# A change to a kernel

A Trainium2 kernel in Tile. Each change is traced through the code before it is run; then its result is given, and at the end why.

## The inputs

From the reference program:

~~~python
D_MODEL = 2048
BATCH = 1
SEQ = 256
DEPTH = 1
BLK = 128
EPS = 1e-6
NEG = -1e30
TINY = 1e-30
FORCE = 1e4
A_DILATIONS = (1, 4, 16)
A_WINDOWS = (128, 512, 2048)
A_GROUPS = 3
A_HEADS = 4
A_HD = 128
B_HEADS = 16
B_KV = 2
B_REP = B_HEADS // B_KV
B_HD = 64
CMP_LEN = 32
CMP_STRIDE = 16
CMP_HIDDEN = 128
SLC_LEN = 64
N_SEL = 16
WIN = 512
N_BRANCH = 2
X_HEADS = 4
X_HD = 128
N_MEM = 256
PEER_HEADS = 8
PEER_DK = 256
N_KEYS = 128
N_EXPERTS = N_KEYS * N_KEYS
PEER_TOPK = 16
PEER_V_SCALE = 0.25
A_QKV_COLS = 3 * A_GROUPS * A_HEADS * A_HD
B_Q_COLS = B_HEADS * B_HD
B_KV_COLS = 3 * 2 * B_KV * B_HD
B_GATE_COLS = B_HEADS * 3
MERGE_COLS = N_BRANCH * D_MODEL
IN_COLS = A_QKV_COLS + B_Q_COLS + B_KV_COLS + B_GATE_COLS + MERGE_COLS
SPLITS = [A_QKV_COLS, A_QKV_COLS + B_Q_COLS, A_QKV_COLS + B_Q_COLS + B_KV_COLS, A_QKV_COLS + B_Q_COLS + B_KV_COLS + B_GATE_COLS]
kernel_name = 'hybrid_dilated_nsa_peer_block'
_drawn_inputs = setup_inputs
def setup_inputs(seed: int = 0) -> dict:
    key = jax.random.key(seed)
    ks = jax.random.split(key, 25)
    L, D = DEPTH, D_MODEL
    def nrm(k, shape, scale):
        return jax.random.normal(k, shape, jnp.float32) * scale
    def gain(k, shape):
        return 1.0 + 0.01 * jax.random.normal(k, shape, jnp.float32)
    return {
        'x': nrm(ks[0], (BATCH, SEQ, D), 1.0),
        'mem': nrm(ks[1], (BATCH, N_MEM, D), 1.0),
        'norm_mix': gain(ks[2], (L, D)),
        'w_in': nrm(ks[3], (L, D, IN_COLS), D ** -0.5),
        'w_cmp_k1': nrm(ks[4], (L, CMP_LEN * B_HD, CMP_HIDDEN), (CMP_LEN * B_HD) ** -0.5),
        'w_cmp_k2': nrm(ks[5], (L, CMP_HIDDEN, B_HD), CMP_HIDDEN ** -0.5),
        'pe_cmp_k': nrm(ks[6], (L, CMP_LEN, B_HD), 0.1),
        'w_cmp_v1': nrm(ks[7], (L, CMP_LEN * B_HD, CMP_HIDDEN), (CMP_LEN * B_HD) ** -0.5),
        'w_cmp_v2': nrm(ks[8], (L, CMP_HIDDEN, B_HD), CMP_HIDDEN ** -0.5),
        'pe_cmp_v': nrm(ks[9], (L, CMP_LEN, B_HD), 0.1),
        'w_up_a': nrm(ks[10], (L, A_HEADS * A_HD, D), (A_HEADS * A_HD) ** -0.5),
        'w_up_b': nrm(ks[11], (L, B_HEADS * B_HD, D), (B_HEADS * B_HD) ** -0.5),
        'w_out': nrm(ks[12], (L, D, D), D ** -0.5),
        'norm_x': gain(ks[13], (L, D)),
        'norm_mem': gain(ks[14], (L, D)),
        'w_xq': nrm(ks[15], (L, D, X_HEADS * X_HD), D ** -0.5),
        'w_xkv': nrm(ks[16], (L, D, 2 * X_HEADS * X_HD), D ** -0.5),
        'w_xo': nrm(ks[17], (L, X_HEADS * X_HD, D), (X_HEADS * X_HD) ** -0.5),
        'norm_ffn': gain(ks[18], (L, D)),
        'w_pq': nrm(ks[19], (L, D, PEER_HEADS * PEER_DK), D ** -0.5),
        'sub_keys1': nrm(ks[20], (L, N_KEYS, PEER_DK // 2), (PEER_DK // 2) ** -0.5),
        'sub_keys2': nrm(ks[21], (L, N_KEYS, PEER_DK // 2), (PEER_DK // 2) ** -0.5),
        'expert_u': nrm(ks[22], (L, N_EXPERTS, D), D ** -0.5),
        'expert_v': nrm(ks[23], (L, N_EXPERTS, D), PEER_V_SCALE),
        'norm_final': gain(ks[24], (D,)),
    }
def setup_inputs(seed=0):
    import zlib
    import numpy as np
    out = dict(_drawn_inputs(seed))
    spreads = {}
    factors = {'norm_mix': 5.828,
     'pe_cmp_k': 8.0,
     'norm_x': 8.0,
     'norm_mem': 8.0,
     'norm_ffn': 34.336,
     'norm_final': 32.179}
    for name, (base, spread) in spreads.items():
        noise = np.random.default_rng([zlib.crc32(name.encode()), seed]).standard_normal(out[name].shape)
        drawn = base * np.exp(spread * noise) if base else spread * noise
        out[name] = __import__('jax').numpy.asarray(drawn.astype(out[name].dtype))
    for name, factor in factors.items():
        out[name] = (out[name] * factor).astype(out[name].dtype)
    return out
~~~

## The kernel

This version passes the check below. Parts that the changes do not touch are left out, as marked.

~~~python
from contextlib import ExitStack, contextmanager
import numpy as np
import concourse.bacc as _bacc
import concourse.bass as bass
import concourse.tile as tile
from concourse import mybir
from concourse.bass_utils import run_bass_kernel_spmd
F32 = mybir.dt.float32
R = mybir.dt.float32r
U32 = mybir.dt.uint32
AF = mybir.ActivationFunctionType
ALU = mybir.AluOpType
AX = mybir.AxisListType
PSUM = bass.MemoryType.PSUM
D = 2048
T = 256
KT = D // 128
EPS = 1e-6
NEG = -1e30
TINY = 1e-30
DIL = (1, 4, 16)
XSCALE = 128.0 ** -0.5
BSCALE = 0.125
A_SLOPES = [float(np.float32(2.0 ** (-8.0 * (i + 1) / 12))) for i in range(12)]
B_SLOPES = [float(np.float32(2.0 ** (-8.0 * (i + 1) / 16))) for i in range(16)]
ROW_NAMES = ("norm_mix", "norm_x", "norm_mem", "norm_ffn")
NA = 160
GROUPS = ((192, 64, 2), (160, 32, 4))
NE1 = 76
NPF = 7
GA = 4
LAG = 3
RATE = 0.415
SYNC = mybir.DependencyInfo(mybir.DependencyClass.Sync, mybir.DependencyReason.DATA)
class Ctx:
    pass
class Banks:
    def __init__(self, pool, tags):
        self.pool, self.tags, self.n = pool, tags, 0
    def tile(self, shape, dt, name):
        self.n += 1
        return self.pool.tile(shape, dt, name=name, tag=self.tags[(self.n - 1) % len(self.tags)])
def drain(gen):
    for _ in gen:
        pass
def setup(tc, I, out):
    c = Ctx()
    c.tc, c.nc, c.I, c.out = tc, tc.nc, I, out
    nc = c.nc
    c.guards = []
    def pool(name, bufs=1, space=None, side=None):
        kw = {}
        if space is not None:
            kw["space"] = space
        if side is not None:
            kw["side"] = side
        g = tc.tile_pool(name=name, bufs=bufs, **kw)
        return g, g.__enter__()
    c.pool = pool
    c.g_const, c.cp = pool("const")
    c.g_raw, c.rawp = pool("raw", 3)
    c.g_hl, c.hlp = pool("hl", 4)
    c.g_rp, c.rp = pool("rp")
    c.g_pp, c.pp = pool("ps", 1, PSUM)
# ... lines 65 to 68 left out
    c.ident = c.cp.tile([128, 128], F32, name="ident")
    nc.sync.dma_start(c.ident[:], I["cst"][:, 0:128])
    c.gains = c.cp.tile([128, 4, KT], F32, name="gains")
    nc.scalar.dma_start(c.gains[:], I["gains"])
    c.iota = c.cp.tile([128, 128], F32, name="iota")
    nc.gpsimd.dma_start(c.iota[:], I["cst"][:, 128:256])
    c.mhalf = c.cp.tile([128, 2], F32, name="mhalf")
    nc.gpsimd.memset(c.mhalf[:], -0.5)
    return c
def rpage(c, shape, name):
    tag = c.rfree.pop(0)
    t = c.rp.tile(shape, R, name=name, tag=tag)
    return t, tag
def tick(c):
    c.n_tick += c.rate
    if c.n_tick < 1:
        return
    c.n_tick -= 1
    for g in list(c.bg):
        try:
            with tc_after(c, [c.last_sub, c.last_mm, c.last_act]):
                next(g)
            return
        except StopIteration:
            c.bg.remove(g)
def pipeline(items):
    depth = max(len(i) for i in items)
    for t in range(len(items) + depth - 1):
        for s in reversed(range(depth)):
            i = t - s
            if 0 <= i < len(items) and s < len(items[i]):
                items[i][s]()
        yield
def finish_bg(c):
    while c.bg:
        drain(c.bg.pop(0))
def split_unit(c, src, cols=512, raw=None, hl=None):
    nc = c.nc
    if raw is None:
        raw = c.rawp.tile([128, 2, 512], F32, name="raw", tag="raw")
    nc.sync.dma_start(raw[:, :, :cols], src)
    res = []
    for k in range(2):
        if hl is None:
            h = c.hlp.tile([128, 512], R, name="wh")
            l = c.hlp.tile([128, 512], R, name="wl")
# ... lines 115 to 120 left out
def proj_tok(c, unit, nk, X, evac, cols=512):
    nc = c.nc
    ps = [c.pj.tile([128, 512], F32, name="pj") for _ in range(2)]
# ... lines 124 to 136 left out
    for hf in range(2):
        evac(hf, ps[hf])
def first_x(c, X):
    c.xz = c.cp.tile([128, 512], R, name="xz")
    c.nc.scalar.copy(c.xz[:, 0:256], X(0)[0].bitcast(F32))
    c.nc.scalar.activation(c.xz[:, 256:512], c.ident[:, 0:1].to_broadcast([128, 256]), AF.Copy, scale=0.0)
def proj_col(c, unit, nk, X, evac, step, pre=None, mid=None):
    nc = c.nc
    ps = [c.pj.tile([128, 2, 256], F32, name="pj") for _ in range(2)]
# ... lines 146 to 166 left out
    for i in range(2):
        evac(i, ps[i])
def sumsq(c, ss, hf, nb, x, tmp):
    nc = c.nc
    if hf == 0:
        nc.scalar.activation(tmp[:, 0, :], x, AF.Square, accum_out=ss[:, hf, nb:nb + 1])
    else:
        nc.vector.scalar_tensor_tensor(tmp[:, 1, :], x, 1.0, x, ALU.mult, ALU.mult,
                                       accum_out=ss[:, hf, nb:nb + 1])
def rstd_of(c, ss, name):
    nc = c.nc
    ms = c.cp.tile([128, 2], F32, name=name + "_ms", tag="ms", bufs=2)
    rs = c.cp.tile([128, 2], F32, name=name + "_rs", tag="rs", bufs=2)
    nc.vector.reduce_sum(ms[:], ss[:], axis=AX.X)
    nc.vector.tensor_scalar(ms[:], ms[:], 1.0 / D, EPS, ALU.mult, ALU.add)
    nc.gpsimd.tensor_tensor(rs[:], ms[:], c.mhalf[:], op=ALU.pow)
    return rs
def rstd_row(c, rs, psp, pstag, name):
    nc = c.nc
    ps = psp.tile([128, 512], F32, name=pstag)
    for hf in range(2):
        nc.tensor.matmul(ps[:, hf * 128:hf * 128 + 128], rs[:, hf:hf + 1].to_broadcast([128, 128]), c.ident[:],
                         start=True, stop=True)
    row = c.cp.tile([128, 256], F32, name=name, tag="rsrow", bufs=2)
    nc.scalar.copy(row[:], ps[:, 0:256])
    return row
@contextmanager
def tc_after(c, insts):
    with ExitStack() as st:
        for i in insts:
            st.enter_context(c.tc.issue_after(i))
        yield
def new_ss(c, name):
    return c.cp.tile([128, 2, 4], F32, name=name, tag="ss", bufs=2)
def gain_T(c, src, dst, gi, nb, psp, pstag, qs=(0, 1)):
    nc = c.nc
    for q in qs:
        ps = psp.tile([128, 2, 256], F32, name=pstag)
# ... lines 205 to 215 left out
def split_ps(c, h, l, ps):
    c.nc.scalar.copy(h, ps)
    c.nc.vector.tensor_sub(l, ps, h.bitcast(F32))
def phase1(c):
    nc, I, pool = c.nc, c.I, c.pool
# ... lines 221 to 223 left out
    def page(shape, name, dt=F32):
        p, tag = free.pop(0)
        return p.tile(shape, dt, name=name, tag=tag), (p, tag)
    scp, trp, pvp = Banks(c.pp, ["s0", "s1"]), Banks(c.pp, ["tr"]), Banks(c.pp, ["pv"])
    cst = I["cst"]
    tmp, tmp_s = page([128, 2, 512], "sqtmp")
    xs = [page([128, 2, 512], f"x{nb}") for nb in range(4)]
    for nb in range(4):
        for hf in range(2):
# ... lines 233 to 235 left out
    N = lambda kt: (nT[kt // 4][0][0][:, kt % 4, :], nT[kt // 4][1][0][:, kt % 4, :])
# ... lines 237 to 240 left out
    def x_T(nb):
        stats["last"] = gain_T(c, lambda hf: xsrc(hf, nb), N, 0, nb, turns, "tx")
    def ahead(u):
        if u in (1, 3, 5):
            x_T((u + 1) // 2)
        if u == 6:
            with tc_after(c, stats["last"]):
                for nb in range(4):
                    for hf in range(2):
                        sumsq(c, ss, hf, nb, xsrc(hf, nb), tmp)
            stats["rs"] = rstd_of(c, ss, "n0")
        if u == 7:
            stats["row"] = rstd_row(c, stats["rs"], trp, "tr", "row0")
# ... lines 254 to 257 left out
    aq, ak, av = [], [], []
    def to_cols(t, row):
        def f(i, ps):
            nc.vector.tensor_mul(t[:, 2 * i:2 * i + 2, :], ps[:], row[:, None, :].to_broadcast([128, 2, 256]))
        return f
# ... lines 263 to 266 left out
    free.extend(s for _, s in xs)
    for g in range(3):
        ak.append(page([128, 4, 256], f"ak{g}"))
    for g in range(3):
        av.append(page([128, 2, 512], f"av{g}"))
    def to_tok(t, rs):
        def f(hf, ps):
            nc.scalar.activation(t[:, hf, :], ps[:], AF.Copy, scale=rs[:, hf:hf + 1])
        return f
    mem = [page([128, 2, 512], f"mem{nb}") for nb in range(4)]
    mT = [(page([128, 4, 256], f"mh{i}", R), page([128, 4, 256], f"ml{i}", R)) for i in range(4)]
    M = lambda kt: (mT[kt // 4][0][0][:, kt % 4, :], mT[kt // 4][1][0][:, kt % 4, :])
# ... lines 279 to 284 left out
        for nb in range(4):
# ... lines 286 to 293 left out
        for nb in range(4):
# ... lines 295 to 312 left out
    free.extend(s for _, s in mem)
    attA, attB = pool("att", 2, side="right")
    ya = [page([128, 4, 256], "yah", R), page([128, 4, 256], "yal", R)]
    def item_a(hf, h, sh):
# ... lines 317 to 321 left out
        def scores():
            banks = [scp.tile([128, 2, 256], F32, name="sc") for _ in range(2)]
# ... lines 324 to 327 left out
            S = v["S"] = attB.tile([128, 4, 256], F32, name="S")
            st = v["st"] = attB.tile([128, 8], F32, name="st", bufs=4)
# ... lines 330 to 334 left out
        def exps():
            S, st = v["S"], v["st"]
            nc.scalar.activation(S[:, 0:3, :nk], S[:, 0:3, :nk], AF.Exp, bias=st[:, 1:2], scale=XSCALE,
                                 accum_out=st[:, 2:3])
            nc.vector.reciprocal(st[:, 3:4], st[:, 2:3])
        def flip():
            PT = v["PT"] = attB.tile([128, 8, 128], F32, name="PT")
            for i0 in range(0, len(pairs), 4):
                grp = pairs[i0:i0 + 4]
                tr = trp.tile([128, 4, 128], F32, name="tr")
                for i, (g, kt) in enumerate(grp):
                    nc.tensor.transpose(tr[:, i, :], v["S"][:, g, kt * 128:kt * 128 + 128], c.ident[:])
                (nc.scalar.copy if i0 else nc.vector.tensor_copy)(PT[:, i0:i0 + len(grp), :], tr[:, :len(grp), :])
        def values():
            if h == 0:
                sh["pv"] = pvp.tile([128, 4, 128], F32, name="pv")
                sh["O"] = attB.tile([128, 4, 128], F32, name="O", bufs=1)
            pv = sh["pv"]
            for i, (g, kt) in enumerate(pairs):
                nc.tensor.matmul(pv[:, h, :], v["PT"][:, i, :], av[g][0][:, kt, h * 128:h * 128 + 128],
                                 start=i == 0, stop=i == len(pairs) - 1)
            nc.scalar.activation(sh["O"][:, h, :], pv[:, h, :], AF.Copy, scale=v["st"][:, 3:4])
        def out_t():
            tr = trp.tile([128, 4, 128], F32, name="tr")
            for k in range(4):
                nc.tensor.transpose(tr[:, k, :], sh["O"][:, k, :], c.ident[:])
            split_ps(c, ya[0][0][:, :, q0:q0 + 128], ya[1][0][:, :, q0:q0 + 128], tr[:])
        return [scores, exps, flip, values] + ([out_t] if h == 3 else [])
    def attn_a():
        items = []
        for hf in range(2):
            sh = {}
            items += [item_a(hf, h, sh) for h in range(4)]
        yield from pipeline(items)
        free.extend(s for _, s in aq + ak + av)
        yield
# ... lines 371 to 378 left out
    gates = c.cp.tile([128, 2, 48], F32, name="gates")
    def ev_kv(hf, ps):
        nc.scalar.activation(vtok[:, hf, 0:256], ps[:, 0:256], AF.Copy, scale=rs0[:, hf:hf + 1])
        nc.scalar.activation(gates[:, hf, :], ps[:, 256:304], AF.Sigmoid, scale=rs0[:, hf:hf + 1])
# ... lines 383 to 385 left out
    kc = c.cp.tile([128, 32], F32, name="kc")
    vcbd = attB.tile([128, 4, 128], F32, name="vcbd", bufs=1)
    mg = []
    def compress():
# ... lines 390 to 395 left out
        perm = attB.tile([128, 128], F32, name="perm", bufs=1)
# ... lines 397 to 399 left out
        for which in range(2):
            w2s.append(attB.tile([128, 128], F32, name="w2"))
            nc.gpsimd.dma_start(w2s[-1][:], I["w2"][which])
            pes.append(attB.tile([128, 16], F32, name="pe"))
            nc.gpsimd.dma_start(pes[-1][:], I["pe"][which])
        yield
        for which in range(2):
            w1 = w1s[which]
            ps = trp.tile([128, 512], F32, name="tr")
# ... lines 409 to 422 left out
            hp = pvp.tile([128, 512], F32, name="pv")
# ... lines 424 to 428 left out
            hid = attB.tile([128, 4, 32], F32, name="hid", bufs=1)
# ... lines 430 to 448 left out
    def item_c(hf, sh):
        q0 = hf * 128
        v = {}
        def scores():
            cs = trp.tile([128, 16, 16], F32, name="tr")
            for r in range(8):
                nc.tensor.matmul(cs[:, 2 * r:2 * r + 2, :].rearrange("p a b -> p (a b)"),
                                 bq[r // 4][0][:, r % 4, q0:q0 + 128], kc[:], start=True, stop=True)
            Sc = v["Sc"] = attB.tile([128, 16, 16], F32, name="Sc", bufs=1)
            st = v["st"] = attB.tile([128, 2, 16], F32, name="cst16")
            nc.vector.scalar_tensor_tensor(Sc[:].rearrange("p a b -> p (a b)"), cs[:].rearrange("p a b -> p (a b)"),
                                           BSCALE, cmask[:, 128 + hf * 256:384 + hf * 256], ALU.mult, ALU.add)
            nc.vector.reduce_max(st[:, 0, :], Sc[:], axis=AX.X)
            nc.vector.tensor_sub(Sc[:], Sc[:], st[:, 0, :][:, :, None].to_broadcast([128, 16, 16]))
        def exps():
            Sc, st = v["Sc"], v["st"]
            nc.scalar.activation(Sc[:], Sc[:], AF.Exp)
            okc = cmask[:, 640 + hf * 16:656 + hf * 16]
            nc.vector.tensor_mul(Sc[:], Sc[:], okc[:, None, :].to_broadcast([128, 16, 16]))
            nc.vector.reduce_sum(st[:, 0, :], Sc[:], axis=AX.X)
            nc.vector.tensor_scalar_max(st[:, 0, :], st[:, 0, :], TINY)
            nc.vector.reciprocal(st[:, 1, :], st[:, 0, :])
            nc.vector.tensor_mul(st[:, 0, :].rearrange("p (r g) -> p r g", g=2),
                                 st[:, 1, :].rearrange("p (r g) -> p r g", g=2),
                                 gates[:, hf, :].rearrange("p (g r b) -> p r g b", g=2, b=3)[:, :, :, 0])
            nc.vector.tensor_mul(Sc[:], Sc[:], st[:, 0, :][:, :, None].to_broadcast([128, 16, 16]))
        def flip():
            ct = trp.tile([128, 2, 128], F32, name="tr")
            for i in range(2):
                nc.tensor.transpose(ct[:, i, :], v["Sc"][:, 8 * i:8 * i + 8, :].rearrange("p a b -> p (a b)"), c.ident[:])
            sh["PcT"] = attB.tile([128, 2, 128], F32, name="PcT")
            nc.scalar.copy(sh["PcT"][:], ct[:])
        return [scores, exps, flip]
    def item_b(hf, r, sh):
# ... lines 483 to 487 left out
        def scores():
            sc = [scp.tile([128, 2, 256], F32, name="sc") for _ in range(2)]
# ... lines 490 to 494 left out
            S = v["S"] = attB.tile([128, 4, 256], F32, name="S")
            st = v["st"] = attB.tile([128, 4, 4], F32, name="stb")
# ... lines 497 to 502 left out
        def exps():
            S, st = v["S"], v["st"]
            for j in range(4):
                e = nc.scalar.activation(S[:, j, :nk], S[:, j, :nk], AF.Exp, bias=st[:, 1, j:j + 1], scale=BSCALE,
                                         accum_out=st[:, 2, j:j + 1])
            c.last_exp = e.ins
            nc.vector.tensor_scalar_max(st[:, 2, :], st[:, 2, :], TINY)
            nc.vector.reciprocal(st[:, 3, :], st[:, 2, :])
            nc.vector.tensor_mul(st[:, 0, :].rearrange("p (a b) -> p a b", a=2),
                                 st[:, 3, :].rearrange("p (a b) -> p a b", a=2),
                                 gates[:, hf, :].rearrange("p (g r b) -> p g r b", g=2, b=3)[:, :, r, 1:3])
            nc.vector.tensor_mul(S[:, :, :nk], S[:, :, :nk], st[:, 0, :][:, :, None].to_broadcast([128, 4, nk]))
        def flip():
            PT = v["PT"] = attB.tile([128, 8, 128], F32, name="PT")
            for i0 in range(0, len(pairs), 4):
                tr = trp.tile([128, 4, 128], F32, name="tr")
                for i, (j, kt) in enumerate(pairs[i0:i0 + 4]):
                    nc.tensor.transpose(tr[:, i, :], v["S"][:, j, kt * 128:kt * 128 + 128], c.ident[:])
                (nc.scalar.copy if i0 else nc.vector.tensor_copy)(PT[:, i0:i0 + 4, :], tr[:])
        def values():
            if r % 4 == 0:
                sh["pv"] = pvp.tile([128, 4, 128], F32, name="pv")
# ... lines 525 to 536 left out
    def attn_b():
        yield from compress()
        c.rate = 0.5
        items = []
        for hf in range(2):
            sh = {}
            items.append(item_c(hf, sh))
            items += [item_b(hf, r, sh) for r in range(8)]
        yield from pipeline(items)
# ... lines 546 to 551 left out
        def ev(hf, ps, t=t):
            nc.scalar.activation(t[0][:, hf, :], ps[:], AF.Copy, scale=rs0[:, hf:hf + 1])
# ... lines 554 to 563 left out
    for nb in range(4):
        nc.gpsimd.dma_start(xr[nb][0][:], I["x"][:, nb * 512:nb * 512 + 512].rearrange("(h p) f -> p h f", p=128))
    mx = [(rpage(c, [128, 4, 256], f"mxh{i}"), rpage(c, [128, 4, 256], f"mxl{i}")) for i in range(4)]
    MX = lambda kt: (mx[kt // 4][0][0][:, kt % 4, :], mx[kt // 4][1][0][:, kt % 4, :])
    YA = lambda kt: (ya[0][0][:, kt, :], ya[1][0][:, kt, :])
    YB = lambda kt: (yb[2 * (kt // 4)][0][:, kt % 4, :], yb[2 * (kt // 4) + 1][0][:, kt % 4, :])
    def gate_ev(t):
        def f(hf, ps):
            nc.vector.tensor_mul(t[:, hf, :], t[:, hf, :], ps[:])
        return f
    def mix_T(nb):
        ga = mg[nb][0]
        for q in range(2):
            ps = trp.tile([128, 2, 256], F32, name="tr")
            for k in range(2):
                for hf in range(2):
                    o = (2 * q + k) * 128
                    nc.tensor.transpose(ps[:, k, hf * 128:hf * 128 + 128], ga[:, hf, o:o + 128], c.ident[:])
            split_ps(c, mx[nb][0][0][:, 2 * q:2 * q + 2, :], mx[nb][1][0][:, 2 * q:2 * q + 2, :], ps[:])
    for nb in range(4):
        ga, gb = mg[nb][0], mg[4 + nb][0]
# ... lines 585 to 588 left out
        for hf in range(2):
            nc.vector.tensor_add(ga[:, hf, :], ga[:, hf, :], gb[:, hf, :])
    def add_ev(t):
        def f(hf, ps):
            nc.vector.tensor_add(t[:, hf, :], t[:, hf, :], ps[:])
        return f
    xk, xk_s = page([128, 4, 256], "xk")
    def last_mix():
        yield
        mix_T(3)
# ... lines 599 to 603 left out
    free.extend(s for _, s in mg + ya + yb)
# ... lines 605 to 607 left out
    XN = lambda kt: (xn[kt // 4][0][0][:, kt % 4, :], xn[kt // 4][1][0][:, kt % 4, :])
# ... lines 609 to 611 left out
    for nb in range(4):
        proj_tok(c, lambda u, b=nb: I["w_out"][b, u], KT, MX, add_ev(xr[nb][0]))
        def x_T(nb=nb):
            gain_T(c, lambda hf: hsrc(hf, nb), XN, 1, nb, trp, "tr")
            if nb == 0:
                first_x(c, XN)
            for hf in range(2):
                sumsq(c, ssx, hf, nb, hsrc(hf, nb), tmp)
            if nb == 3:
                norm_x["rs"] = rstd_of(c, ssx, "nx")
                norm_x["row"] = rstd_row(c, norm_x["rs"], trp, "tr", "rowx")
# ... lines 623 to 626 left out
    def last_x():
        yield
        x_T()
# ... lines 630 to 638 left out
    for hf in range(2):
        q0 = hf * 128
        sc = [scp.tile([128, 2, 256], F32, name="sc") for _ in range(2)]
        for h in range(4):
            nc.tensor.matmul(sc[h // 2][:, h % 2, :], xq[:, h, q0:q0 + 128], xk[:, h, :], start=True, stop=True)
        S = attB.tile([128, 4, 256], F32, name="S")
        st = attB.tile([128, 4, 4], F32, name="stb")
# ... lines 646 to 654 left out
    for hf in range(2):
        q0 = hf * 128
        S, st = xatt[hf]
        PT = attB.tile([128, 8, 128], F32, name="PT")
        for i0 in range(2):
            tr = trp.tile([128, 4, 128], F32, name="tr")
# ... lines 661 to 664 left out
        pv = c.pj.tile([128, 4, 128], F32, name="pv")
        O = attB.tile([128, 4, 128], F32, name="O")
# ... lines 667 to 675 left out
    for hf in range(2):
        q0 = hf * 128
        tr = Banks(c.pp, [("tr", "pv")[hf]]).tile([128, 4, 128], F32, name="tr")
# ... lines 679 to 681 left out
    XO = lambda kt: (xo[0][0][:, kt, :], xo[1][0][:, kt, :])
# ... lines 683 to 686 left out
    def f_T(nb):
        gain_T(c, lambda hf: hsrc(hf, nb), c.FN, 3, nb, trp, "tr")
        if nb == 0:
            first_x(c, c.FN)
        for hf in range(2):
            sumsq(c, ssf, hf, nb, hsrc(hf, nb), tmp)
        nc.sync.dma_start(c.h3[:, nb * 512:nb * 512 + 512].rearrange("(h p) f -> p h f", p=128), xr[nb][0][:])
    def last_f():
        yield
        f_T(3)
        c.rsf = rstd_of(c, ssf, "nf")
        c.rowf = rstd_row(c, c.rsf, trp, "tr", "rowf")
    for nb in range(4):
        proj_tok(c, lambda u, b=nb: I["w_xo"][b, u], 4, XO, add_ev(xr[nb][0]))
# ... lines 701 to 703 left out
    fT += [rpage(c, [128, 2, 2, 256], f"f{i}") for i in (6, 7)]
    c.bg.append(last_f())
    c.pq0 = []
    proj_col(c, lambda u: I["w_pq"][0, u], KT, c.FN, lambda i, ps: c.pq0.append(ps), tk)
    finish_bg(c)
    attX.__exit__(None, None, None)
    for g in (c.g_p1, c.g_pr):
        g.__exit__(None, None, None)
def phase2(c):
    nc, I, pool = c.nc, c.I, c.pool
    g_s2, sp = pool("s2")
    g_ga, gap = pool("ga")
    g_w, wp = pool("wt")
    wta = wp.tile([128, NE1, NA], F32, name="wta")
    flat = wta[:].rearrange("p e n -> p (e n)")
    g_q, qp = pool("rt", side="right")
    skp = Banks(c.pp, ["s0", "s1"])
    up = Banks(c.pp, ["b0", "b1", "b2", "b3", "tr", "pv"])
    eT = [sp.tile([128, NA], F32, name=f"eT{i}") for i in range(3)]
    state = {"E": 0, "N": 0, "wtb": None, "unit": 0, "g": 0.0, "rate": RATE, "early": 0, "done": 0}
    selm = sp.tile([128, len(GROUPS), 128], F32, name="selm")
    nc.gpsimd.dma_start(selm[:], I["sel"])
    identr = qp.tile([128, 128], R, name="identr")
    nc.scalar.copy(identr[:], c.ident[:])
    sk = qp.tile([128, 2, 128], F32, name="sk")
    nc.gpsimd.dma_start(sk[:], I["sub_keys"])
    repk = qp.tile([128, sum(k for _, _, k in GROUPS), 128], F32, name="repk")
    nc.gpsimd.dma_start(repk[:], I["rep"])
    grp = []
    o = 0
    for gi, (t0, n, k) in enumerate(GROUPS):
        cc = 128 // k
        grp.append({"t0": t0, "n": n, "k": k, "cc": cc, "sum": selm[:, gi, :],
                    "rep": [repk[:, o + j, :] for j in range(k)],
                    "idx": sp.tile([128, cc], U32, name=f"idx{gi}"), "gate": sp.tile([128, cc], F32, name=f"gate{gi}"),
                    "a": sp.tile([128, cc], F32, name=f"a{gi}"), "rs": sp.tile([128, 1], F32, name=f"rs{gi}")})
        o += k
    v = qp.tile([128, 2, 16, 16], F32, name="v")
    ix = qp.tile([128, 2, 16, 16], U32, name="ix")
    ixk = qp.tile([128, 2, 16, 16], U32, name="ixk")
    key = qp.tile([128, 16], U32, name="key")
    nc.vector.tensor_scalar_mul(key[:], c.iota[:, 0:16], 128.0)
    vs = qp.tile([128, 2, 8, 16], F32, name="vs")
    ci = qp.tile([128, 2, 8, 16], U32, name="ci")
    cands = {}
    def top16(vals, idx, src, tmp):
        nc.vector.max(vals[:, 0:8], src)
        nc.vector.max_index(idx[:, 0:8], vals[:, 0:8], src)
        nc.vector.match_replace(tmp, vals[:, 0:8], src, -3.0e38)
        nc.vector.max(vals[:, 8:16], tmp)
        nc.vector.max_index(idx[:, 8:16], vals[:, 8:16], tmp)
    efs = [qp.tile([128, 4, 128], F32, name=f"ef{hf}") for hf in range(2)]
    def route(b, hf, sb):
        for j in range(4):
            a = 4 * b + j
            tmp = qp.tile([128, 256], F32, name="tmp", bufs=2)
            top16(v[:, hf, a, :], ix[:, hf, a, :], sb[:, j, :], tmp[:, 0:128])
            if j % 2:
                h = a // 2
                cand = qp.tile([128, 16, 16], F32, name=f"cand{hf}", bufs=2)
                nc.gpsimd.tensor_tensor(cand[:], v[:, hf, 2 * h, :][:, :, None].to_broadcast([128, 16, 16]),
                                        v[:, hf, 2 * h + 1, :][:, None, :].to_broadcast([128, 16, 16]), op=ALU.add)
                cands[h, hf] = cand
            yield
        nc.vector.tensor_tensor(ixk[:, hf, 4 * b:4 * b + 4, :], ix[:, hf, 4 * b:4 * b + 4, :],
                                key[:, None, :].to_broadcast([128, 4, 16]), op=ALU.bitwise_or)
        for h in (2 * b, 2 * b + 1):
            tmp = qp.tile([128, 256], F32, name="tmp", bufs=2)
            top16(vs[:, hf, h, :], ci[:, hf, h, :], cands.pop((h, hf))[:].rearrange("p a b -> p (a b)"), tmp[:])
            yield
        cif = ci[:, hf, 2 * b:2 * b + 2, :].rearrange("p b c -> p (b c)")
        for s in range(2):
            at = qp.tile([128, 2, 16], U32, name="at", bufs=2)
            nc.vector.tensor_scalar(at[:].rearrange("p b c -> p (b c)"), cif, (240, 15)[s], (3, 7)[s],
                                    ALU.bitwise_and, ALU.logical_shift_left)
            eq = qp.tile([128, 2, 16, 16], U32, name="eq", bufs=1)
# ... lines 780 to 783 left out
            nc.vector.tensor_reduce(efs[hf][:, s, b * 32:b * 32 + 32], eq[:].rearrange("p k c j -> p (k c) j"),
                                    axis=AX.X, op=ALU.min)
            yield
    def gates(hf, hs):
        n = hs.stop - hs.start
        gs = qp.tile([128, 2, 8], F32, name="gs")
        g3 = efs[hf][:, 2, 16 * hs.start:16 * hs.stop].rearrange("p (a c) -> p a c", c=16)
        v3 = vs[:, hf, hs, :]
        nc.vector.tensor_sub(g3, v3, v3[:, :, 0:1].to_broadcast([128, n, 16]))
        yield
        yield
        nc.scalar.activation(g3, g3, AF.Exp)
        yield
        nc.vector.reduce_sum(gs[:, 0, 0:n], g3, axis=AX.X)
        nc.vector.reciprocal(gs[:, 1, 0:n], gs[:, 0, 0:n])
        nc.vector.tensor_mul(g3, g3, gs[:, 1, 0:n][:, :, None].to_broadcast([128, n, 16]))
    def give(b):
        ef = efs[1]
        sl = slice(32 * b, 32 * b + 32)
        nc.vector.scalar_tensor_tensor(ef[:, 3, sl], ef[:, 0, sl], 128.0, ef[:, 1, sl], ALU.mult, ALU.add)
        yield from gates(1, slice(2 * b, 2 * b + 2))
        for _ in range(LAG):
            yield
        for g in grp:
            k, w = g["k"], 32 // g["k"]
            ps = skp.tile([128, 2, w], F32, name="sc")
            for j in range(k):
                nc.tensor.matmul(ps[:], g["rep"][j], ef[:, 2:4, 32 * b + j * w:32 * b + j * w + w],
                                 start=j == 0, stop=j == k - 1)
            nc.scalar.copy(g["gate"][:, b * w:b * w + w], ps[:, 0, :])
            nc.vector.tensor_copy(g["idx"][:, b * w:b * w + w], ps[:, 1, :])
            if b == 0:
                pr = skp.tile([128, 1], F32, name="sc")
                for j in range(k):
                    nc.tensor.matmul(pr[:], g["rep"][j], c.rsf[:, 1:2], start=j == 0, stop=j == k - 1)
                nc.scalar.copy(g["rs"][:], pr[:])
        yield
    def turned(hf):
        na = min(128, NA - 128 * hf)
        for i in range(3):
            ps = skp.tile([128, 128], F32, name="sc")
            nc.tensor.transpose(ps[:], efs[hf][:, i, :], c.ident[:])
            nc.scalar.copy(eT[i][:, hf * 128:hf * 128 + na], ps[:, 0:na])
    def paced(ins):
        c.tc.add_manual_dep(ins.ins, c.last_sub.name, SYNC, reason="pace")
    def rows():
        gn = gap.tile([128, D], F32, name="ga", tag="ga", bufs=GA)
        for g in grp:
            x = g["x"] = gap.tile([128, D], F32, name="gx", tag="gx", bufs=2)
            for k in range(g["k"]):
                paced(nc.gpsimd.dma_start(x[k * g["n"]:(k + 1) * g["n"], :], c.h3[g["t0"]:g["t0"] + g["n"], :]))
        paced(nc.gpsimd.dma_start(gn[:], I["norm_ffn"].to_broadcast([128, D])))
        def norm():
            for g in grp:
                nc.vector.scalar_tensor_tensor(g["x"][:], g["x"][:], g["rs"][:], gn[:], ALU.mult, ALU.mult)
        return norm
    def fetch(g, i, table, use):
        t = gap.tile([128, D], F32, name="ga", tag="ga", bufs=GA)
        paced(nc.gpsimd.indirect_dma_start(out=t[:], out_offset=None, in_=table,
                                           in_offset=bass.IndirectOffsetOnAxis(ap=g["idx"][:, i:i + 1], axis=0)))
        return lambda: use(g, i, t)
    def dot(g, i, t):
        nc.vector.scalar_tensor_tensor(t[:], t[:], 1.0, g["x"][:], ALU.mult, ALU.mult, accum_out=g["a"][:, i:i + 1])
        if i == g["cc"] - 1:
            nc.scalar.activation(g["a"][:], g["a"][:], AF.Gelu_apprx_tanh)
            nc.vector.tensor_mul(g["a"][:], g["a"][:], g["gate"][:])
    def add(g, i, t):
        if i == 0:
            g["acc"] = gap.tile([128, D], F32, name="acc", tag="gx", bufs=2)[:]
            nc.vector.tensor_scalar_mul(g["acc"], t[:], g["a"][:, 0:1])
        else:
            nc.vector.scalar_tensor_tensor(g["acc"], t[:], g["a"][:, i:i + 1], g["acc"], ALU.mult, ALU.add)
    steps = [rows]
    for b in range(4):
        for g in grp:
            steps += [lambda g=g, i=i: fetch(g, i, I["ur"], dot) for i in range(b * g["cc"] // 4, (b + 1) * g["cc"] // 4)]
    for g in grp:
        steps += [lambda g=g, i=i: fetch(g, i, I["vr"], add) for i in range(g["cc"])]
    steps.insert(len(steps) - grp[1]["cc"] + 8, lambda: fold(grp[0]))
    def fold(g):
        for nb in range(4):
            z = c.pp.tile([128, 512], F32, name="zf", tag=state["spare"][nb % 2])
            r = share_sums(g, z, nb)
            x = state["hres"][nb][r, 1, :]
            nc.vector.tensor_add(x, x, z[r, :])
        return lambda: None
    def share_sums(g, z, nb):
        r = slice(g["t0"] - 128, g["t0"] - 128 + g["n"])
        nc.tensor.matmul(z[r, :], g["sum"][:, r], g["acc"][:, nb * 512:nb * 512 + 512], start=True, stop=True,
                         skip_group_check=True)
        return r
    def gathered():
        wait = []
        for st in steps:
            wait.append(st())
            if len(wait) == GA:
                wait.pop(0)()
            yield
        for w in wait:
            w()
    gq = []
    gather = gathered()
    def gtick():
        state["unit"] += 1
        if not gq:
            return
        if state["unit"] == 256:
            state["rate"] = (len(steps) - state["done"] - state["early"] - 1) / 250
        state["g"] += state["rate"]
        while state["g"] >= 1 and gq:
            state["g"] -= 1
            drainstep()
    def drainstep():
        state["done"] += 1
        try:
            next(gq[0])
        except StopIteration:
            gq.pop(0)
    def spread():
        g_q.__exit__(None, None, None)
        state["g2"], wbp = pool("wtb", side="right")
        wtb = state["wtb"] = wbp.tile([128, 128 - NE1, NA], F32, name="wtb")
        c.rate, c.n_tick = (NA // 4 + 1) / (236 - state["unit"]), 0
        for n0 in range(0, NA, 4):
            gp = skp.tile([128, 4, 128], F32, name="gp")
            for j in range(4):
                n = n0 + j
                oh1 = sp.tile([128, 128], F32, name="oh1", bufs=6)
                oh2 = sp.tile([128, 128], F32, name="oh2", bufs=6)
# ... lines 913 to 934 left out
    def tk():
        state["pq"] = state.get("pq", 0) + 1
        if state["pq"] % 6 == 0 and len(ahead) < NPF:
            i = len(ahead)
            nc.sync.dma_start(pf[i], I["u"][i // 8, i % 8])
            ahead.append(pf[i])
        tick(c)
        if "from" in state and state["pq"] - state["from"] >= 4 and state["early"] < grp[0]["cc"] // 4:
            state["from"] = state["pq"]
            early()
    def early():
        state["early"] = state.get("early", 0) + 1
        next(gather)
    def last():
        yield from gates(0, slice(0, 8))
        for _ in range(LAG):
            yield
        turned(0)
        turned(1)
        yield
        yield from spread()
    for b in range(4):
        qt = qp.tile([128, 4, 256], F32, name="qt", bufs=1)
# ... lines 958 to 963 left out
        def scores(b=b, qt=qt):
            if b == 0:
                next(gather)
            sb = [page(1024 * NPF + 512 * b, 512).rearrange("p (a b) -> p a b", a=4),
                  qp.tile([128, 4, 128], F32, name="sb", bufs=2)]
            for hf in (1, 0):
                ps = skp.tile([128, 4, 128], F32, name="sc")
# ... lines 971 to 986 left out
        if b == 0:
            for k0 in range(0, KT, 3):
                n = min(3, KT - k0)
                ps = skp.tile([128, 3, NA], F32, name="sc")
# ... lines 991 to 996 left out
    xr = [c.rp.tile([128, 6, NA], F32, name=f"xr{i}", tag=f"rp{i}") for i in range(3)]
    raws = Banks(None, [(c.rawp, "raw")] * 3 + [(c.rp, f"rp{i}") for i in range(3, 8)]
)
    def load(src):
        raws.n += 1
        p, tag = raws.tags[(raws.n - 1) % len(raws.tags)]
        t = p.tile([128, 2, 512], F32, name="raw", tag=tag)
        nc.sync.dma_start(t[:], src)
        return t
# ... lines 1006 to 1009 left out
    for b in range(32):
        e0 = 4 * b
        ps = [up.tile([128, 512], F32, name="up") for _ in range(4)]
# ... lines 1013 to 1027 left out
        for j in range(4):
            e = e0 + j
            wt = wta[:, e, :] if e < NE1 else state["wtb"][:, e - NE1, :]
            if Nd:
                gl = sp.tile([128, NA], F32, name="gl", bufs=5)
# ... lines 1033 to 1040 left out
    yt = [c.pp.tile([128, 512], F32, name=f"y_{t}", tag=t) for t in tags]
# ... lines 1042 to 1045 left out
    def mm(e, d, raw):
        wt = wta[:, e, :] if e < NE1 else state["wtb"][:, e - NE1, :]
        o = yt[d // 3][:, d % 3 * NA:d % 3 * NA + NA]
        c.last_mm = c.last_sub = nc.tensor.matmul(o, raw[:, d // 4 % 2, d % 4 * 128:d % 4 * 128 + 128], wt,
                                      start=e == 0 and d % 3 == 0, stop=e == 127, skip_group_check=True).ins
    kept = {}
    for e in range(128):
        for u in range(2):
            raw = load(I["v"][e, u])
            for d in range(8 * u, 8 * u + 8):
                if e < 126:
                    mm(e, d, raw)
                else:
                    kept[e, d] = raw
            gtick()
        if e == 44:
            for nb in range(4):
                nc.gpsimd.dma_start(hres[nb], c.h3[:, nb * 512:nb * 512 + 512].rearrange("(h p) f -> p h f", p=128))
            for i in range(2):
                nc.gpsimd.dma_start(gb[i], I["norm_final"][:, i * 1024:i * 1024 + 1024].to_broadcast([128, 1024])
                                    .rearrange("p (a b) -> p a b", a=2))
    while gq:
        drainstep()
    ysb = [c.hlp.tile([128, 512], F32, name="ysb", tag="wh") for i in range(4)]
    ysb += [c.hlp.tile([128, 512], F32, name="ysb", tag="wl") for i in range(2)]
    sq = c.rawp.tile([128, 2, 512], F32, name="sq", tag="raw")
    fin = c.cp.tile([128, 2, 8], F32, name="fin")
    ss, rs = [fin[:, hf, 0:4] for hf in range(2)], [fin[:, hf, 5:6] for hf in range(2)]
    n1 = NA - 128
    def close(i):
        ds = range(3 * i, min(3 * i + 3, KT))
        for d in ds:
            for e in (126, 127):
                mm(e, d, kept[e, d])
        w = len(ds) * NA
        (nc.scalar.copy if i % 2 else nc.vector.tensor_copy)(ysb[i][:, 0:w], yt[i][:, 0:w])
    def turn(nb):
        zt = (spare, tags[0:2], tags[2:4], spare)[nb]
        z = [c.pp.tile([128, 512], F32, name=f"z{h}", tag=zt[h]) for h in range(2)]
        y = [ysb[d // 3][:, d % 3 * NA:d % 3 * NA + NA] for d in range(4 * nb, 4 * nb + 4)]
        for i in range(4):
            nc.tensor.transpose(z[0][:, i * 128:i * 128 + 128], y[i][:, 0:128], c.ident[:])
        for i in range(4):
            nc.tensor.matmul(z[1][0:n1, i * 128:i * 128 + 128], y[i][:, 128:NA], c.ident[:], start=i == 0, stop=True,
                             skip_group_check=True)
        share_sums(grp[1], z[1], nb)
        for hf in range(2):
            x = hres[nb][:, hf, :]
            n = 128 if hf == 0 else GROUPS[0][0] - 128
            nc.vector.tensor_add(x[0:n], x[0:n], z[hf][0:n, :])
            nc.scalar.activation(sq[:, hf, :], x, AF.Square, accum_out=ss[hf][:, nb:nb + 1])
    def stat(hf):
        ms = fin[:, hf, 4:5]
        nc.vector.reduce_sum(ms, ss[hf], axis=AX.X)
        nc.vector.tensor_scalar(ms, ms, 1.0 / D, EPS, ALU.mult, ALU.add)
        nc.gpsimd.tensor_tensor(rs[hf], ms, c.mhalf[:, 0:1], op=ALU.pow)
    def norm(hf, nb):
        x = hres[nb][:, hf, :]
        if nb == 0:
            nc.scalar.activation(x, x, AF.Copy, scale=rs[hf])
            nc.gpsimd.tensor_mul(x, x, gb[0][:, 0, :])
        else:
            nc.vector.scalar_tensor_tensor(x, x, rs[hf], gb[nb // 2][:, nb % 2, :], ALU.mult, ALU.mult)
    def store(hf, nb):
        nc.sync.dma_start(c.out[0, hf * 128:hf * 128 + 128, nb * 512:nb * 512 + 512], hres[nb][:, hf, :])
# ... lines 1111 to 1120 left out
    for hf in range(2):
        stat(hf)
    for hf in range(2):
        for nb in (0, 1, 2, 3):
            norm(hf, nb)
    for hf in range(2):
        for nb in (1, 2, 3, 0):
# ... lines 1128 to 1130 left out
def build(tc, I, out):
    c = setup(tc, I, out)
    g_dr, dr = c.pool("dr", 1, bass.MemoryType.DRAM)
    c.h3 = dr.tile([256, 2048], F32, name="h3")
    phase1(c)
    phase2(c)
    for g in (g_dr, c.g_pp, c.g_rp, c.g_hl, c.g_raw, c.g_const):
        g.__exit__(None, None, None)
def units(w, nb, cols=512):
    k = w.shape[0]
    return np.ascontiguousarray(w.reshape(k // 256, 2, 128, nb, cols).transpose(3, 0, 2, 1, 4))
def constants():
    cst = np.zeros((128, 1958), np.float32)
    cst[:, 0:128] = np.eye(128)
    cst[:, 128:256] = np.arange(128)[None, :]
    row = np.arange(128)
    cst[:, 256:384] = ((row[:, None] // 16) % 2) == (row[None, :] // 64)
    diff = 128 + row[:, None] - np.arange(256)[None, :]
    for i, dil in enumerate(DIL):
        ok = (diff >= 0) & (diff % dil == 0) & (diff // dil <= 128)
        cst[:, 384 + 256 * i:640 + 256 * i] = np.where(ok, diff, -NEG)
    cst[:, 1152:1408] = np.where(diff >= 0, diff, -NEG)
    for hf in range(2):
        dist = (hf * 128 + row)[:, None] - (16 * np.arange(16)[None, :] + 31)
        ok = (dist >= 0) & (np.arange(16)[None, :] < 15)
        slopes = np.array(B_SLOPES, np.float32).reshape(2, 8).T.reshape(16)
        bias = np.where(ok[:, None, :], -slopes[None, :, None] * dist[:, None, :].astype(np.float32), NEG)
        cst[:, 1408 + 256 * hf:1664 + 256 * hf] = bias.reshape(128, 256)
        cst[:, 1920 + 16 * hf:1936 + 16 * hf] = ok
    cst[:, 1956:1958] = (row[:, None] // 64) == np.arange(2)[None, :]
    cst[:, 1952:1956] = (row[:, None] // 32) == np.arange(4)[None, :]
    return cst
def selections():
    row = np.arange(128)
    sums, rep = [], []
    for t0, n, k in GROUPS:
        sums.append((row[:, None] % n) + t0 - 128 == row[None, :])
        rep += [(row[:, None] == t0 - 128 + row[None, :] % n) & (row[None, :] // n == j) for j in range(k)]
    return [np.stack(a, 1).astype(np.float32) for a in (sums, rep)]
def pack(inp):
    f = lambda n: np.asarray(inp[n])
    a = {"cst": constants()}
    a["x"] = np.ascontiguousarray(f("x")[0])
    a["mem"] = np.ascontiguousarray(f("mem")[0])
    a["gains"] = np.ascontiguousarray(np.stack([f(n)[0].reshape(KT, 128) for n in ROW_NAMES]).transpose(2, 0, 1))
    w = f("w_in")[0]
    qb = w[:, 4608:5632].reshape(D, 2, 8, 64).transpose(0, 2, 1, 3).reshape(D, 1024)
    kv = w[:, 5632:6400].reshape(D, 6, 128)
    a["w_in"] = units(np.concatenate([w[:, :4608], qb, kv[:, 0], kv[:, 1], kv[:, 2], kv[:, 4], w[:, 6448:]], 1), 20)
    a["w_in304"] = units(np.concatenate([kv[:, 3], kv[:, 5], w[:, 6400:6448]], 1), 1, 304)[0]
    w1 = np.stack([f("w_cmp_k1")[0], f("w_cmp_v1")[0]]).reshape(2, 16, 128, 128)
    a["w1"] = np.ascontiguousarray(w1.transpose(0, 2, 1, 3))
    w2 = np.stack([f("w_cmp_k2")[0], f("w_cmp_v2")[0]])
    a["w2"] = np.ascontiguousarray(np.concatenate([w2, w2], 2))
    pe = np.stack([f("pe_cmp_k")[0], f("pe_cmp_v")[0]]).reshape(2, 16, 128)
    a["pe"] = np.ascontiguousarray(pe.transpose(0, 2, 1))
    a["w_up_a"] = units(f("w_up_a")[0], 4)
    a["w_up_b"] = units(f("w_up_b")[0].reshape(2, 8, 64, D).transpose(1, 0, 2, 3).reshape(1024, D), 4)
    a["w_out"] = units(f("w_out")[0], 4)
    a["w_xq"] = units(f("w_xq")[0], 1)
    a["w_xkv"] = units(f("w_xkv")[0], 2)
    a["w_xo"] = units(f("w_xo")[0], 4)
    a["w_pq"] = units(f("w_pq")[0], 4)
    a["sub_keys"] = np.ascontiguousarray(np.stack([f("sub_keys1")[0], f("sub_keys2")[0]]).transpose(2, 0, 1))
    u = f("expert_u")[0].reshape(128, 32, 4, 8, 2, 128)
    a["u"] = np.ascontiguousarray(u.transpose(1, 3, 5, 4, 2, 0)).reshape(32, 8, 128, 2, 512)
    v = f("expert_v")[0].reshape(128, 128, 2, 2, 512)
    a["v"] = np.ascontiguousarray(v.transpose(1, 2, 0, 3, 4))
    a["ur"] = f("expert_u")[0]
    a["vr"] = f("expert_v")[0]
    a["norm_ffn"] = np.ascontiguousarray(f("norm_ffn"))
    a["sel"], a["rep"] = selections()
    a["norm_final"] = np.ascontiguousarray(f("norm_final")[None, :])
    return a
def kernel(**inputs):
    nc = _bacc.Bacc("TRN2", target_bir_lowering=False, num_devices=1)
    arrays = pack(inputs)
    I = {k: nc.dram_tensor(f"in_{k}_dram", v.shape, mybir.dt.from_np(v.dtype), kind="ExternalInput").ap()
         for k, v in arrays.items()}
    out = nc.dram_tensor("out_0_dram", [1, T, D], F32, kind="ExternalOutput").ap()
    with tile.TileContext(nc) as tc:
        build(tc, I, out)
    r = run_bass_kernel_spmd(nc, [{f"in_{k}_dram": v for k, v in arrays.items()}], core_ids=[0])
    return r.results[0]["out_0_dram"]
~~~

## The check

Each version is built for the chip and then run in the instruction-level simulator with its race detector on. The run must end, and the outputs must be finite and agree with the reference within bounds. A version can fail by a data race, a semaphore race, a deadlock, NaN or inf, wrong values, a read of memory that it has not written, or a refusal by the build. The simulator fills memory that was never written with NaN and refuses most reads of bytes that still belong to an earlier tile. Tile gives a tile its slot at its first write; tiles of one tag take their slots in the order in which the code first writes them, while other ready work may be reordered; a deadlock over slots is found when the kernel is built.

## Change 1, to the kernel above

~~~diff
--- before.py
+++ after.py
@@ -24,13 +24,14 @@
 A_SLOPES = [float(np.float32(2.0 ** (-8.0 * (i + 1) / 12))) for i in range(12)]
 B_SLOPES = [float(np.float32(2.0 ** (-8.0 * (i + 1) / 16))) for i in range(16)]
 ROW_NAMES = ("norm_mix", "norm_x", "norm_mem", "norm_ffn")
-NA = 160
+NA = 156
 GROUPS = ((192, 64, 2), (160, 32, 4))
+FOUR = 156
 NE1 = 76
 NPF = 7
 GA = 4
 LAG = 3
-RATE = 0.415
+RATE = 0.395
 SYNC = mybir.DependencyInfo(mybir.DependencyClass.Sync, mybir.DependencyReason.DATA)
 class Ctx:
     pass
@@ -721,13 +722,13 @@
     up = Banks(c.pp, ["b0", "b1", "b2", "b3", "tr", "pv"])
     eT = [sp.tile([128, NA], F32, name=f"eT{i}") for i in range(3)]
     state = {"E": 0, "N": 0, "wtb": None, "unit": 0, "g": 0.0, "rate": RATE, "early": 0, "done": 0}
-    selm = sp.tile([128, len(GROUPS), 128], F32, name="selm")
+    selm = sp.tile([128, len(GROUPS) + 1, 128], F32, name="selm")
     nc.gpsimd.dma_start(selm[:], I["sel"])
     identr = qp.tile([128, 128], R, name="identr")
     nc.scalar.copy(identr[:], c.ident[:])
     sk = qp.tile([128, 2, 128], F32, name="sk")
     nc.gpsimd.dma_start(sk[:], I["sub_keys"])
-    repk = qp.tile([128, sum(k for _, _, k in GROUPS), 128], F32, name="repk")
+    repk = qp.tile([128, sum(k for _, _, k in GROUPS) + 1, 128], F32, name="repk")
     nc.gpsimd.dma_start(repk[:], I["rep"])
     grp = []
     o = 0
@@ -738,6 +739,11 @@
                     "idx": sp.tile([128, cc], U32, name=f"idx{gi}"), "gate": sp.tile([128, cc], F32, name=f"gate{gi}"),
                     "a": sp.tile([128, cc], F32, name=f"a{gi}"), "rs": sp.tile([128, 1], F32, name=f"rs{gi}")})
         o += k
+    four = {"t0": 128, "n": 32, "cc": 4, "sum": selm[:, len(GROUPS), :], "rep": repk[:, o, :],
+            "mask": qp.tile([128, 32], F32, name="mask4"), "idx": sp.tile([128, 4], U32, name="idx4"),
+            "gate": sp.tile([128, 4], F32, name="gate4"), "a": sp.tile([128, 4], F32, name="a4"),
+            "part": sp.tile([128, 4, 4], F32, name="part4"), "rs": sp.tile([128, 1], F32, name="rs4")}
+    nc.vector.reduce_sum(four["mask"][:], c.ident[:].rearrange("p (t a) -> p a t", t=4), axis=AX.X)
     v = qp.tile([128, 2, 16, 16], F32, name="v")
     ix = qp.tile([128, 2, 16, 16], U32, name="ix")
     ixk = qp.tile([128, 2, 16, 16], U32, name="ixk")
@@ -817,6 +823,17 @@
                 for j in range(k):
                     nc.tensor.matmul(pr[:], g["rep"][j], c.rsf[:, 1:2], start=j == 0, stop=j == k - 1)
                 nc.scalar.copy(g["rs"][:], pr[:])
+        g = four
+        ps = skp.tile([128, 3, 32], F32, name="sc")
+        nc.tensor.matmul(ps[:, 0:2, :], g["rep"], ef[:, 2:4, sl], start=True, stop=True)
+        own = qp.tile([128, 256], F32, name="tmp", bufs=2)[:, 0:64].rearrange("p (a b) -> p a b", a=2)
+        nc.vector.tensor_mul(own, ps[:, 0:2, :], g["mask"][:, None, :].to_broadcast([128, 2, 32]))
+        nc.vector.reduce_sum(g["gate"][:, b:b + 1], own[:, 0, :], axis=AX.X)
+        nc.vector.reduce_sum(own[:, 0, 0:1], own[:, 1, :], axis=AX.X)
+        nc.vector.tensor_copy(g["idx"][:, b:b + 1], own[:, 0, 0:1])
+        if b == 0:
+            nc.tensor.matmul(ps[:, 2, 0:1], g["rep"], c.rsf[:, 1:2], start=True, stop=True)
+            nc.scalar.copy(g["rs"][:], ps[:, 2, 0:1])
         yield
     def turned(hf):
         na = min(128, NA - 128 * hf)
@@ -837,6 +854,36 @@
             for g in grp:
                 nc.vector.scalar_tensor_tensor(g["x"][:], g["x"][:], g["rs"][:], gn[:], ALU.mult, ALU.mult)
         return norm
+    def four_rows():
+        gn = gap.tile([128, D], F32, name="ga", tag="ga", bufs=GA)
+        four["x"] = [c.hlp.tile([128, 512], F32, name="x4", tag="wh") for _ in range(4)]
+        for q in range(4):
+            for k in range(4):
+                paced(nc.gpsimd.dma_start(four["x"][q][32 * k:32 * k + 32, :],
+                                          c.h3[FOUR + k:FOUR + k + 1, q * 512:q * 512 + 512].to_broadcast([32, 512])))
+        paced(nc.gpsimd.dma_start(gn[:], I["norm_ffn"].to_broadcast([128, D])))
+        def norm():
+            for q in range(4):
+                x = four["x"][q]
+                nc.vector.scalar_tensor_tensor(x[:], x[:], four["rs"][:], gn[:, q * 512:q * 512 + 512], ALU.mult, ALU.mult)
+        return norm
+    def four_dot(g, i, t):
+        for q in range(4):
+            s = t[:, q * 512:q * 512 + 512]
+            nc.vector.scalar_tensor_tensor(s, s, 1.0, g["x"][q][:], ALU.mult, ALU.mult, accum_out=g["part"][:, i, q:q + 1])
+        if i == 3:
+            nc.vector.reduce_sum(g["a"][:], g["part"][:], axis=AX.X)
+            nc.scalar.activation(g["a"][:], g["a"][:], AF.Gelu_apprx_tanh)
+            nc.vector.tensor_mul(g["a"][:], g["a"][:], g["gate"][:])
+    def four_add(g, i, t):
+        if i == 0:
+            g["acc"] = [c.hlp.tile([128, 512], F32, name="acc4", tag="wl") for _ in range(4)]
+        for q in range(4):
+            s, acc = t[:, q * 512:q * 512 + 512], g["acc"][q][:]
+            if i == 0:
+                nc.vector.tensor_scalar_mul(acc, s, g["a"][:, 0:1])
+            else:
+                nc.vector.scalar_tensor_tensor(acc, s, g["a"][:, i:i + 1], acc, ALU.mult, ALU.add)
     def fetch(g, i, table, use):
         t = gap.tile([128, D], F32, name="ga", tag="ga", bufs=GA)
         paced(nc.gpsimd.indirect_dma_start(out=t[:], out_offset=None, in_=table,
@@ -857,8 +904,13 @@
     for b in range(4):
         for g in grp:
             steps += [lambda g=g, i=i: fetch(g, i, I["ur"], dot) for i in range(b * g["cc"] // 4, (b + 1) * g["cc"] // 4)]
-    for g in grp:
-        steps += [lambda g=g, i=i: fetch(g, i, I["vr"], add) for i in range(g["cc"])]
+    steps.append(four_rows)
+    steps += [lambda i=i: fetch(four, i, I["ur"], four_dot) for i in range(4)]
+    steps += [lambda i=i: fetch(grp[0], i, I["vr"], add) for i in range(8)]
+    steps += [lambda i=i: fetch(four, i, I["vr"], four_add) for i in range(4)]
+    steps += [lambda i=i: fetch(grp[0], i, I["vr"], add) for i in range(8, grp[0]["cc"])]
+    steps += [lambda i=i: fetch(grp[1], i, I["vr"], add) for i in range(grp[1]["cc"])]
+    steps.insert(len(steps) - grp[1]["cc"] + 4, lambda: fold(four))
     steps.insert(len(steps) - grp[1]["cc"] + 8, lambda: fold(grp[0]))
     def fold(g):
         for nb in range(4):
@@ -869,8 +921,9 @@
         return lambda: None
     def share_sums(g, z, nb):
         r = slice(g["t0"] - 128, g["t0"] - 128 + g["n"])
-        nc.tensor.matmul(z[r, :], g["sum"][:, r], g["acc"][:, nb * 512:nb * 512 + 512], start=True, stop=True,
-                         skip_group_check=True)
+        a = g["acc"]
+        nc.tensor.matmul(z[r, :], g["sum"][:, r], a[nb][:] if isinstance(a, list) else a[:, nb * 512:nb * 512 + 512],
+                         start=True, stop=True, skip_group_check=True)
         return r
     def gathered():
         wait = []
@@ -1091,8 +1144,8 @@
         share_sums(grp[1], z[1], nb)
         for hf in range(2):
             x = hres[nb][:, hf, :]
-            n = 128 if hf == 0 else GROUPS[0][0] - 128
-            nc.vector.tensor_add(x[0:n], x[0:n], z[hf][0:n, :])
+            for r in ((slice(0, 128),), (slice(0, n1), slice(32, 64)))[hf]:
+                nc.vector.tensor_add(x[r], x[r], z[hf][r, :])
             nc.scalar.activation(sq[:, hf, :], x, AF.Square, accum_out=ss[hf][:, nb:nb + 1])
     def stat(hf):
         ms = fin[:, hf, 4:5]
@@ -1166,6 +1219,9 @@
     for t0, n, k in GROUPS:
         sums.append((row[:, None] % n) + t0 - 128 == row[None, :])
         rep += [(row[:, None] == t0 - 128 + row[None, :] % n) & (row[None, :] // n == j) for j in range(k)]
+    four = FOUR - 128 + row // 32
+    sums.append(four[:, None] == row[None, :])
+    rep.append(row[:, None] == four[None, :])
     return [np.stack(a, 1).astype(np.float32) for a in (sums, rep)]
 def pack(inp):
     f = lambda n: np.asarray(inp[n])
~~~

### Trace

1. The diff in order.
- Constants: NA 160→156, FOUR=156, RATE 0.395.
- `selm` grows to 3 blocks and `repk` to 7.
- Dict `four`: idx4, gate4, a4, part4 and rs4 in pool s2; mask4 in pool rt.
- `give`: a [128,3,32] PSUM tile from `skp`, a "tmp" tile, and writes of gate4, idx4 and rs4.
- `four_rows`, `four_dot`, `four_add`: "ga" slots and hlp tags "wh" and "wl".
- `steps` is reordered and gains `fold(four)`.
- `share_sums` accepts a list.
- `turn` splits its add for hf 1.
- `selections` appends one sum and one rep matrix.

2. NA=156: is every token covered once? `turned(1)` takes min(128, 28)=28 columns into eT[:,128:156]. `spread` runs n0=0,4,…,152, 39 trips, the last ending at 155. Token ranges are 0–155 dense, 156–159 four, 160–191 group 1 and 192–255 group 0. No gap and no overlap.

3. Do offsets still fit? `yt` banks hold 3·156=468 of 512 floats. `skp` [128,3,156] fits one bank. The scratch page at 1024·7+512·3 starts counting at float 16·156=2496 and ends at 11712, against 76·156=11856 floats in wta. `xr` has 18 planes for 16. All fit.

4. Space, where 32-byte padding counts. In s2, selm adds 512 B, part4 64, and idx4, gate4, a4 and rs4 32 each: 704 B. In rt, repk adds 512 and mask4 128: 640 B. wta saves 76·16=1216 B; eT and gl go from 640 to 624 and pad back to 640, so they save nothing counted. During routing the growth is about 128 B. After `spread`, rt is gone and wtb saves another 832 B. The whole total cannot be formed because page and pool lines are left out; the growth is small.

5. Are the matrices in the right order? `rep` collects 2+4 blocks, then four's at index 6, and `o` is 6 after the loop. `sums` has four's at index 2=len(GROUPS). rep[k,m]=1 when k=28+m//32, so the matmul output at partition m is the `ef` row of token 156+m//32. Since `ef=efs[1]`, row 28 is token 156. The orientation is right.

6. mask4: `"p (t a) -> p a t", t=4` gives a=32, and the sum over t is 1 where p%32==a. Masked and summed, partition p gets entry 32b+p%32. For b=0, p=0 takes entry 0 of token 156; p=33 takes entry 1 of token 157; for b=3, p=127 takes entry 127 of token 159. Four columns times 32 partitions give 128 picks per token. The first plane, ef slot 2, is the gate; the second, slot 3, is the expert number written by `give`'s first instruction. Each sum has one nonzero term below 16384, so it is exact in fp32.

7. Does the reuse of `own[:, 0, 0:1]` destroy the gates? The gate reduction precedes that write in the trace, and its input for the index is `own[:,1,:]`, disjoint from the output. Tile orders both hazards. The copy to U32 then reads it. The multiply has one PSUM input, which the Trainium skill's PSUM page allows. GpSimd touches no PSUM here.

8. For b==0 a second `start=True` matmul targets ps[:,2,0:1] in the same bank. That PSUM page states that first_mm clears bits and not data, and the first group is one finished matmul. Its write against VectorE's reads of the bank is ordered by Tile's bank tracking. rs4 gets `c.rsf[:,1:2]`, the second token half, which is correct.

9. Tag "tmp" has two slots, and own's uses all fall before the next yield. `skp` alternates s0 and s1; the extra tile only shifts parity, and in printed code its readers follow at once. `route` also finishes each tmp between yields. No cycle appears. mask4 and repk are used only in `give`, before `last` reaches `g_q.__exit__`.

10. Step list: 1+96+1+4+8+4+56+32=202. The first insert is at 202-32+4=174, the second at 203-32+8=179; 204 in all. `four_rows` is 97, four_dot 98–101, group 0 add begins at 102, four_add is 110–113, group 1 add begins at 170. A use runs three steps after its fetch, so four's a is ready at 104 and first used at 113. The last four_add runs at 116, well before fold(four) at 174. Group 0's last, 169, runs at 172, before 179.

11. Slots: at most three waiting plus one new "ga" tile, with `four_rows` using one for gn, equals GA=4. "gx" order is x0, x1, acc0, acc1; the last group dot (96) runs at 99, before acc0 at 105. acc0 takes a freed slot, acc1 the other. Closed.

12. hlp: four "wh" tiles for x4 die after four_dot; four "wl" tiles for acc4 die after fold(four). ysb takes "wh" four times and "wl" twice only after `while gq` empties. Could another hlp user sit between? The printed v loads come from `raws` in F32 and the printed u load in `tk` goes to `pf`, not hlp; some lines of the u loop are left out, and no printed line shows a conflict. Tag size is 2 KiB in every case.

13. x4: partitions 32k..32k+31 receive h3 row 156+k, columns of q, for all 16 pairs, so every byte is written. The source repeats, which the DMA page permits. The scale uses rs4 and matching gn columns. four_dot's part4 writes all 16 entries before the reduction to [128,4]. Indirect reads use idx4 columns 0–3, all filled by give(0..3), which precede the late steps.

14. Is fold(four) too early for hres? RATE gives at most about 101 steps in 256 u units, plus at most 17 early ones: 118 at most. At that bound the remaining 85 spread over 250 units, 0.34 each; 56 more steps take about 165 units, near e=82. A later start of gq only moves it later. Closed.

15. share_sums(four): r=0:32, lhsT [128,32], nonzero in columns 28–31; output quadrant 0. Rows 0–27 gain zero. `turn` then adds z[1][0:28] and z[1][32:64]; rows 28–31, unwritten in that z, are skipped, and 64–127 come from fold(grp[0]). The old single 0:64 add would have read 28–31; the split avoids it. n1 is assigned before `turn` runs. The next matmuls with start false in columns of quadrant 0 follow one clearing first, as needed.

16. Weighing: no fault was found. The riskiest new access is the read of PSUM rows in `turn`, closed by `(slice(0, n1), slice(32, 64))`; next are the hlp slots, closed by draining gq before ysb. What remains is the unseen space total and left-out lines. The forecast is a pass.

Verdict before the run: it passes the check (chance of passing: 86 in 100).

### Result

The version passed the check. It also gave the right result on a Trainium2 chip.

## Why change 1 passed

A near version read memory that it had not written, or went out of bounds:

~~~text
RuntimeError: Attempt to read data for psum tensor z1_18126 (id: 461) accessed memory that's potentially conflicting with
  - zf_17117 (line 917, 
~~~

From that version to this one:

~~~diff
--- before.py
+++ after.py
@@ -1145,6 +1145,6 @@
         for hf in range(2):
             x = hres[nb][:, hf, :]
-            n = 128 if hf == 0 else GROUPS[0][0] - 128
-            nc.vector.tensor_add(x[0:n], x[0:n], z[hf][0:n, :])
+            for r in ((slice(0, 128),), (slice(0, n1), slice(32, 64)))[hf]:
+                nc.vector.tensor_add(x[r], x[r], z[hf][r, :])
             nc.scalar.activation(sq[:, hf, :], x, AF.Square, accum_out=ss[hf][:, nb:nb + 1])
     def stat(hf):
~~~

The place most easily broken is the last add in `turn`. With `NA = 156`, `n1` is 28, so the identity matmuls write `z[1][0:n1, ...]`, rows 0–27. `share_sums(grp[1], z[1], nb)` writes rows 160-128=32 to 63. Nothing in `turn` writes rows 28–31 of that tile; the sums for tokens 156–159 were already added to `hres` by `fold(four)`.

The version reads only `(slice(0, n1), slice(32, 64))`, exactly the written rows.

The near version kept `n = ... GROUPS[0][0] - 128`, 64, and read `z[hf][0:n, :]`, rows 28–31 included. The refusal names `z1` as the tile read and `zf`, a tile of `fold`, as the conflicting tile. `zf` takes `state["spare"]`; `turn` takes `spare` for `nb` 0 and 3, so the refused read is likely one of these.

In the earlier kernel `NA = 160` gave `n1` = 32, which joined 32–63 with no gap; that protected the single add. The deciding rule, that most reads of bytes still belonging to an earlier tile are refused, comes from the stated check and the message.

By the code, leftover PSUM in rows 28–31 would be added to tokens 156–159; the near version on a chip is not run.

The trace in hindsight. The forecast was right. Step 15 decided it: rows 28–31 are "unwritten in that z", and the split add skips them; the near run confirms that the single 0:64 add fails. One number is off: step 14 counts 85 remaining steps at its bound, but 204 less 118 is 86; at that bound the rate stays at 0.34 per unit and the step's conclusion holds.

Recounted and holding: 202 steps and 204 with both folds, folds at 174 and 179, 468 floats per bank, 128 B of growth while routing.

Step 4 could not form the full space total, and step 12 leaned on unseen lines of the u loop for the `hlp` tags. The successful build settles the space and slot doubts; the correct chip result supports the masks and indices of steps 5 and 6.

To carry over. When a change shrinks the row count that one matmul writes into a shared PSUM tile, recompute the written partition ranges and check that each later read covers only those, especially where two writers used to meet without a gap.
